# A change to a kernel

A Trainium2 kernel in Tile. Each change is traced through the code before it is run; then its result is given, and at the end why.

## The inputs

From the reference program:

~~~python
D_MODEL = 1024
BATCH = 1
SEQ = 256
DEPTH = 2
N_MIXERS = 2
N_META = 16
D_FF = 2816
CONV_WIDTH = 3
HEAD_DIM = 64
V_DIM = 2 * HEAD_DIM
N_HEADS = D_MODEL // (2 * HEAD_DIM)
ROT_DIM = HEAD_DIM // 4
ROPE_THETA = 500000.0
Q_BLOCK = 128
FRONT_PAD = Q_BLOCK - N_META
N_CONV_LAYERS = (DEPTH + N_MIXERS - 1) // N_MIXERS
N_ATTN_LAYERS = DEPTH // N_MIXERS
NORM_EPS = 1e-6
SUBLN_EPS = 1e-5
NEG_INF = -1e30
HGRN_HEADS = 4
HGRN_KEY = 128
HGRN_VAL = 128
HGRN_KW = HGRN_HEADS * HGRN_KEY
HGRN_VW = HGRN_HEADS * HGRN_VAL
HGRN_CHUNK = 64
POOL_WINDOWS = (2, 4, 8, 16)
POOL_GROUP = 128
POOL_WIDTH = POOL_GROUP * len(POOL_WINDOWS)
FOX_HEADS = 16
FOX_HEAD_DIM = 64
FOX_WIDTH = FOX_HEADS * FOX_HEAD_DIM
FOX_BLOCK = 128
EVEN_IN = 2 * HGRN_KW + 2 * HGRN_VW + 2 * POOL_WIDTH
EVEN_MIX = HGRN_VW + POOL_WIDTH
ODD_IN = 4 * FOX_WIDTH + FOX_HEADS
N_EVEN = (DEPTH + 1) // 2
N_ODD = DEPTH // 2
EPS = 1e-6
_drawn_inputs = setup_inputs
def setup_inputs(seed=0):
    out = dict(first_inputs(seed))
    for name, value in second_inputs(seed + 1).items():
        if name != "x":
            out[name + "_2"] = value
    return out
def setup_inputs(seed=0):
    import zlib
    import numpy as np
    out = dict(_drawn_inputs(seed))
    spreads = {}
    factors = {'attn_subln_g': 4.893,
     'ln_ffn2': 3.231,
     'norm_g_2': 5.641,
     'ada_b_2': 5.787,
     'hgrn_lb_2': 8.0,
     'hgrn_onorm_g_2': 8.0,
     'pool_scale_2': 8.0,
     'fox_b_f_2': 4.202,
     'fox_qnorm_g_2': 8.0,
     'fox_knorm_g_2': 8.0}
    for name, (base, spread) in spreads.items():
        noise = np.random.default_rng([zlib.crc32(name.encode()), seed]).standard_normal(out[name].shape)
        drawn = base * np.exp(spread * noise) if base else spread * noise
        out[name] = __import__('jax').numpy.asarray(drawn.astype(out[name].dtype))
    for name, factor in factors.items():
        out[name] = (out[name] * factor).astype(out[name].dtype)
    return out
~~~

## The kernel

This version passes the check below. Parts that the changes do not touch are left out, as marked.

~~~python
import math
from collections import deque
from contextlib import ExitStack
import numpy as np
import concourse.bass as bass
import concourse.tile as tile
from concourse import mybir
F32 = mybir.dt.float32
F32R = mybir.dt.float32r
BF16 = mybir.dt.bfloat16
U32 = mybir.dt.uint32
AF = mybir.ActivationFunctionType
ARS = AF.Abs_reciprocal_sqrt
ALU = mybir.AluOpType
AX = mybir.AxisListType
P = 128
D = 1024
KT = D // P
NMETA = 16
T = 272
TX = 256
DFF = 2816
FT = DFF // P
SUB = 16
UNIT = 8
NCHUNK = 201
NUNIT = 401
NH = 6
NL = 5
ROW = 320
AT = {"x1": 16, "h1": 0, "xc": 16, "x2": 12, "h2": 4, "x3": 20, "h3": 48, "xa": 16, "x4": 0, "h4": 0, "xe": 16, "xo": 16}
WARM_SUMS, WARM_NORM, WARM_START = 4, 14, 24
LAMBDA_INIT = 0.8 - 0.6 * math.exp(-0.3)
LEVELS = (1, 2, 4, 8, 16, 32, 64)
WINDOWS = (2, 4, 8, 16)
class Cols:
    def __init__(self):
        self.at, self.n = {}, 0
    def add(self, name, n):
        self.at[name] = (self.n, self.n + n)
        self.n += n
CV = Cols()
# ... lines 43 to 61 left out
CT = Cols()
# ... lines 63 to 70 left out
    def put(name, v):
        c, o = (CT, t) if name in CT.at else (CT2, t2)
        a, b = c.at[name]
        o[: v.shape[0], a:b] = v.reshape(v.shape[0], -1)
# ... lines 75 to 93 left out
        same = p[:, None] // (2 * m) == p[None, :] // (2 * m)
# ... lines 95 to 100 left out
class Weights:
    def __init__(self, nc, pool, src):
        self.nc, self.pool, self.src = nc, pool, src
        self.plan = []
        self.raw, self.h, self.l = {}, {}, {}
        self.c = self.hn = self.ln = 0
    def load(self, parts=(SUB,), between=None):
        t = self.pool.tile([P, SUB * P], F32, tag="raw", name=f"raw{self.c}", bufs=3)
        a = 0
        for n in parts:
            b = a + n * P
            self.nc.sync.dma_start(out=t[:, a:b], in_=self.src[self.c, :, a:b])
            a = b
            if between and (f := between.pop(0)):
                f()
        self.raw[self.c] = t
        self.c += 1
    def chunk(self, c):
        while self.c <= min(c + 1, NCHUNK - 1):
            self.load()
        return self.raw[c]
    def part(self, u):
        w = UNIT * P
        return self.chunk(u // 2)[:, (u % 2) * w : (u % 2 + 1) * w]
    def split(self, uh, ul):
        while self.hn <= min(uh, NUNIT - 1):
            u, self.hn = self.hn, self.hn + 1
            r = self.part(u)
            self.h[u] = self.pool.tile([P, UNIT * P], F32R, tag="wh", name=f"wh{u}", bufs=NH)
            self.nc.scalar.copy(self.h[u], r)
        while self.ln <= min(ul, NUNIT - 1):
            u, self.ln = self.ln, self.ln + 1
            r = self.part(u)
            self.l[u] = self.pool.tile([P, UNIT * P], F32R, tag="wl", name=f"wl{u}", bufs=NL)
            self.nc.vector.tensor_tensor(out=self.l[u], in0=r, in1=self.h[u].bitcast(F32), op=ALU.subtract)
    def ahead(self):
        u = (len(self.plan) - 1) // UNIT
        self.split(u + NH - 1, u + NL - 1)
    def half(self, a):
        if a == 0:
            self.h[0] = self.pool.tile([P, UNIT * P], F32R, tag="wh", name="wh0", bufs=NH)
            self.l[0] = self.pool.tile([P, UNIT * P], F32R, tag="wl", name="wl0", bufs=NL)
            self.hn = self.ln = 1
        s = slice(a * UNIT * P // 2, (a + 1) * UNIT * P // 2)
        r = self.part(0)[:, s]
        self.nc.scalar.copy(self.h[0][:, s], r)
        self.nc.vector.tensor_tensor(out=self.l[0][:, s], in0=r, in1=self.h[0][:, s].bitcast(F32), op=ALU.subtract)
    def take(self, key):
        i = len(self.plan)
        self.plan.append(key)
        u, s = divmod(i, UNIT)
        if s == 0 and u > 0:
            self.split(u + NH - 2, u + NL - 2)
        return self.h[u][:, s * P : (s + 1) * P], self.l[u][:, s * P : (s + 1) * P]
def build(tc, nc, ap, stop=99):
    V, A, G, PE, S = nc.vector, nc.scalar, nc.gpsimd, nc.tensor, nc.sync
    mult, add, sub = ALU.mult, ALU.add, ALU.subtract
    def stt(out, a, s, b, op0, op1, **k):
        V.scalar_tensor_tensor(out=out, in0=a, scalar=s, in1=b, op0=op0, op1=op1, **k)
    def tt(e, out, a, b, op):
        e.tensor_tensor(out=out, in0=a, in1=b, op=op)
    def ts(e, out, a, s1, op0, s2=None, op1=None):
        if op1 is None:
            e.tensor_scalar(out=out, in0=a, scalar1=s1, scalar2=None, op0=op0)
        else:
            e.tensor_scalar(out=out, in0=a, scalar1=s1, scalar2=s2, op0=op0, op1=op1)
    sets = {AF.Silu: "silu_and_others", AF.Sigmoid: "sigmoid_and_others", AF.Exp: "natural_log_exp_and_others", AF.Ln: "natural_log_exp_and_others", ARS: "abs_reciprocal_sqrt_and_small"}
    loaded = [None]
    def table(f):
        if f in sets and loaded[0] != sets[f]:
            loaded[0] = sets[f]
            A.preload_act_table_set(sets[f])
    def act(out, a, f, **k):
        table(f)
        A.activation(out=out, in_=a, func=f, **k)
    glob = tc.tile_pool(name="glob", bufs=1)
    psp = tc.tile_pool(name="psum", bufs=4, space=bass.MemoryType.PSUM)
    with glob as gp, psp as ps, tc.tile_pool(name="tmp", bufs=2) as tp, tc.manual_schedule():
        def acc(tag="acc"):
            return ps.tile([P, 512], F32, tag=tag, name=tag)
        block1 = ExitStack()
        bp = block1.enter_context(tc.tile_pool(name="block1", bufs=1))
        def tmp(tag, n=T, dt=F32, bufs=2, pool=None):
            return (pool or tp).tile([P, n], dt, tag=tag, name=tag, bufs=bufs)
        cv = gp.tile([P, CV.n], F32, name="cv")
        ct = gp.tile([P, CT.n], F32, name="ct")
        H = gp.tile([P, KT, T], F32, name="H")
        xparts = [gp.tile([P, KT * ROW], F32R, name=n) for n in ("xh", "xl")]
        xh = xl = None
        def rows(t, a, n):
            return t.rearrange("p (k t) -> p k t", t=ROW)[:, :, a : a + n]
        def place_x(a):
            nonlocal xh, xl
            xh, xl = (rows(t, a, T) for t in xparts)
        fs = bp.tile([P, KT, T], F32, name="fs")
        W = Weights(nc, gp, ap["wst"])
        lam0 = CV.at["lam"][0]
        S.dma_start(out=cv[:, :lam0], in_=ap["cvec"][:, :lam0])
        hk = lambda a, b: S.dma_start(out=H[:, a:b], in_=ap["xT"][:, a:b])
        table(ARS)
        hk(0, 1)
        W.load((4, 4, 8), between=[lambda: hk(1, 2), lambda: hk(2, 4), lambda: hk(4, 6)])
        W.load((8, 8), between=[lambda: hk(6, 8)])
        W.load()
        def cvc(name, j=0, n=1):
            a = CV.at[name][0] + j
            return cv[:, a : a + n]
        def ctc(name, a=0, n=None):
            lo, hi = CT.at[name]
            return ct[:, lo + a : (hi if n is None else lo + a + n)]
        ones, ident = ctc("ones"), ctc("ident")
        V.memset(ones, 1.0)
        sm = gp.tile([P, 16], F32, name="sm")
        V.memset(sm[:, 0:1], 1e-6)
        V.memset(sm[:, 1:2], 1e-5)
        V.memset(sm[:, 2:3], D * 1e-6)
        eps6, eps5, epsD = (sm[:, i : i + 1] for i in range(3))
        half = gp.tile([P, 4 * KT], F32, name="half")
        for n, (i, w) in enumerate(((0, "ffn1"), (0, "ffn2"), (1, "ffn1"), (1, "ffn2"))):
            ts(V, half[:, n * KT : (n + 1) * KT], cvc(f"{w}{i}1", 0, KT), 0.5, mult)
        mod = gp.tile([P, 2, 24], F32, name="mod")
        idle = gp.tile([P, 256], BF16, name="idle")
        G.memset(idle, 0.0)
        def warm(n):
            if n:
                p = acc("m")
                for _ in range(n):
                    PE.matmul(p[:, :256], idle[:, :P], idle, start=True, stop=True)
        def mm3(out, w, a, b, start, stop):
            PE.matmul(out, w[0], a, start=start, stop=False)
            PE.matmul(out, w[0], b, start=False, stop=False)
            PE.matmul(out, w[1], a, start=False, stop=stop)
        def ada(dp):
            cond = dp.tile([P, D], F32, name="cond")
            S.dma_start(out=cond, in_=ap["crep"])
            S.dma_start(out=ct[:, P:], in_=ap["ctab"])
            S.dma_start(out=cv[:, lam0:], in_=ap["cvec"][:, lam0:])
            steps = [(l, j) for l in range(2) for j in range(24)]
            raws = {}
            def load(i):
                if i < len(steps):
                    raws[i] = dp.tile([P, D], F32, tag="aw", name="aw", bufs=2)
                    S.dma_start(out=raws[i], in_=ap["ada"][steps[i]])
            load(0)
            yield
            yield
            act(cond, cond, AF.Silu)
            for i, (l, j) in enumerate(steps):
                load(i + 1)
                w = raws.pop(i)
                tt(G, w, w, cond, mult)
                yield
                act(w, w, AF.Copy, accum_out=mod[:, l, j : j + 1])
                if j == 23:
                    tt(V, mod[:, l], mod[:, l], cvc(f"adab{l}", 0, 24), add)
                yield
        identb, trib = gp.tile([P, P], BF16, name="identb"), gp.tile([P, P], BF16, name="trib")
        lam, lt = gp.tile([P, 4], F32, name="lam"), tmp("bt", bufs=3)[:, :64]
        lbt = gp.tile([P, 6, 4], F32, name="lbt")
        nlam, sg, qg8 = lam[:, 2:3], lam[:, 3:4], sm[:, 3:4]
        lb, oml = lbt[:, 4], lbt[:, 5]
        def mixer_constants():
            V.tensor_copy(identb, ident)
            V.tensor_copy(trib, ctc("tri"))
            ts(V, sg, cvc("subg"), 1.0 - LAMBDA_INIT, mult)
            ts(V, qg8, cvc("qg"), 0.125, mult)
            for e in range(2):
                tt(V, lt, cvc("lam", e * 128, 64), cvc("lam", e * 128 + 64, 64), mult)
                V.tensor_reduce(out=lam[:, e : e + 1], in_=lt, axis=AX.X, op=add)
            rows = [cvc(f"lb{i}", 0, 4) for i in range(3)]
            tt(V, lbt[:, 0], rows[0], rows[1], ALU.max)
            tt(V, lbt[:, 0], lbt[:, 0], rows[2], ALU.max)
            for i in range(3):
                tt(V, lbt[:, 1 + i], rows[i], lbt[:, 0], sub)
            act(lam[:, 0:2], lam[:, 0:2], AF.Exp)
            act(lbt[:, 1:4], lbt[:, 1:4], AF.Exp)
            tt(V, lam[:, 2:3], lam[:, 1:2], lam[:, 0:1], sub)
            ts(V, lam[:, 2:3], lam[:, 2:3], -LAMBDA_INIT, add)
            tt(V, lbt[:, 4], lbt[:, 1], lbt[:, 2], add)
            tt(V, lbt[:, 4], lbt[:, 4], lbt[:, 3], add)
            V.reciprocal(out=lbt[:, 4], in_=lbt[:, 4])
            tt(V, lbt[:, 4], lbt[:, 4], lbt[:, 1], mult)
            ts(V, lbt[:, 5], lbt[:, 4], -1.0, mult, 1.0, add)
        def root(out, src, dim, epscol, direct):
            if direct:
                act(out, src, ARS, scale=1.0 / dim, bias=epscol)
            else:
                act(out, src, AF.Ln, scale=1.0 / dim, bias=epscol)
                act(out, out, AF.Exp, scale=-0.5)
        def rstd_stages(src, n, dim, eps, epscol, tag="r", newton=V, pool=None, direct=False):
            w = max(n, T)
            s, r0, v = (tmp(f"rs{i}", w, pool=pool, bufs=1 if pool else 2)[:, :n] for i in range(3))
            r = tmp(tag, w, pool=pool)[:, :n]
            root(r0, src, dim, epscol, direct)
            ts(V, s, src, 1.0 / dim, mult, eps, add)
            yield
            if newton is V:
                tt(V, v, r0, r0, mult)
                stt(v, v, -0.5, s, mult, mult)
                stt(r, v, 1.5, r0, add, mult)
            else:
                tt(G, v, r0, r0, mult)
                tt(G, v, v, s, mult)
                ts(G, v, v, -0.5, mult, 1.5, add)
                tt(G, r, v, r0, mult)
            return r
        def rstd(*a, **k):
            g = rstd_stages(*a, **k)
            while True:
                try:
                    next(g)
                except StopIteration as e:
                    return e.value
        class Stats:
            def __init__(self, n):
                self.n, self.k, self.last = n, 0, None
                self.sacc = tmp("sacc")[:, :n]
            def add(self, src, last=False):
                if self.k == 0:
                    act(self.sacc, src, AF.Square)
                else:
                    sq = tmp("sq", bufs=3)[:, : self.n]
                    act(sq, src, AF.Square)
                    if last:
                        self.last = sq
                    else:
                        tt(G, self.sacc, self.sacc, sq, add)
                self.k += 1
            def sums(self):
                pm = acc("m")[:, : self.n]
                PE.matmul(pm, ones, self.sacc, start=True, stop=self.last is None)
                if self.last is not None:
                    PE.matmul(pm, ones, self.last, start=False, stop=True)
                return pm
        def post_tile(st, p, k, tok, gpost):
            st.add(p, k == KT - 1)
            act(fs[:, k, tok], p, AF.Copy, scale=gpost[:, k : k + 1])
        def boundary(st, tok, gpre, last=False, prologue=False, dst=None, at=None):
            if at is not None:
                place_x(at)
            n = tok.stop - tok.start
            dst = dst or tok
            first = st is not None and not last
            if first:
                fg, hg, x0 = (tmp(t, pool=bp)[:, :n] for t in ("f1", "f2", "f3"))
                ts(G, fg, fs[:, 0, tok], gpre[:, 0:1], mult, -16.0, mult)
                ts(G, hg, H[:, 0, tok], gpre[:, 0:1], mult)
            if st is not None:
                warm(WARM_SUMS)
                src = st.sums()
                warm(WARM_NORM)
                r0, v, r = (tmp(t)[:, :n] for t in ("rs1", "rs2", "r"))
                act(r0, src, ARS, scale=1.0, bias=epsD)
                if first:
                    tt(G, fg, fg, r0, mult)
                tt(V, v, r0, r0, mult)
                stt(v, src, D * 1e-6, v, add, mult)
                if first:
                    stt(fg, v, 3.0, fg, sub, mult)
                stt(r, v, 3.0, r0, sub, mult)
                if first:
                    tt(V, xh[:, 0, dst], fg, hg, add)
                    tt(G, x0, fg, hg, add)
            pre = Stats(n)
            def update(k):
                h = H[:, k, tok]
                if st is not None:
                    t = tmp("bt", bufs=3)[:, :n]
                    stt(t, fs[:, k, tok], -16.0, r, mult, mult)
                    tt(V, h, h, t, add)
                return h
            def low(k):
                if first and k == 0:
                    tt(G, xl[:, 0, dst], x0, xh[:, 0, dst].bitcast(F32), sub)
                else:
                    stt(xl[:, k, dst], H[:, k, tok], gpre[:, k : k + 1], xh[:, k, dst].bitcast(F32), mult, sub)
            for k in range(first, KT):
                h = update(k)
                if first and k == 1:
                    low(0)
                if not last:
                    act(xh[:, k, dst], h, AF.Copy, scale=gpre[:, k : k + 1])
                if prologue:
                    low(k)
                    if k < 2:
                        W.half(k)
                    elif k % 2 == 0:
                        W.split(k // 2, k // 2)
                elif not last and k > first:
                    low(k - 1)
                pre.add(h, last and k == KT - 1)
            if not last and not prologue:
                low(KT - 1)
            if first:
                pre.add(update(0))
            if prologue:
                W.split(NH - 2, NL - 2)
            return pre
        def pre_rstd(pre, n, direct=False):
            return rstd(pre.sums(), n, D, 1e-6, eps6, tag="rpre", direct=direct)
        active = []
        def slot():
            for g in list(active):
                if next(g, 1) == 1:
                    active.remove(g)
        def dense(keys, rhs, n, tag="acc"):
            p = acc(tag)[:, :n]
            for k, key in enumerate(keys):
                a, b = rhs(k)
                mm3(p, W.take(key), a, b, k == 0, k == len(keys) - 1)
                if k == 3 and active:
                    slot()
            return p
        def dense_group(keysets, rhs, n, order=None, tags=("acc",) * 4):
            pl = [acc(tags[i])[:, :n] for i in range(len(keysets))]
            nk = len(keysets[0])
            order = order or list(range(nk))
            for i, k in enumerate(order):
                a, b = rhs(k)
                if i:
                    for p, keys in zip(pl, keysets):
                        mm3(p, W.take(keys[k]), a, b, False, i == nk - 1)
                else:
                    ws = [W.take(keys[k]) for keys in keysets]
                    for part in range(2):
                        for p, w in zip(pl, ws):
                            PE.matmul(p, w[part], a, start=part == 0, stop=False)
                    for p, w in zip(pl, ws):
                        PE.matmul(p, w[0], b, start=False, stop=False)
                if active:
                    slot()
            return pl
        def xrhs(tok):
            return lambda k: (xh[:, k, tok], xl[:, k, tok])
        def ready_rhs(oh, ol, ready):
            def rhs(k):
                while k not in ready:
                    slot()
                return oh[:, k], ol[:, k]
            return rhs
        side = deque()
        def side_step():
            if side:
                try:
                    next(side[0])
                except StopIteration:
                    side.popleft()
        def ffn(i, name, tok, pre, gpost, between=None, at=0):
            n = tok.stop - tok.start
            with tc.tile_pool(name="ffn", bufs=1) as fp:
                hh, hl = (rows(fp.tile([P, FT * ROW], F32R, name=m), at, n) for m in ("hh", "hl"))
                gu = lambda half, j: [(f"{name}_w_gu", i, k, half * FT + j) for k in range(KT)]
                x = xrhs(tok)
                state = {}
                def part1(j, pg, pu):
                    t1 = tmp("f1", pool=bp)[:, :n]
                    tt(V, t1, pg, r, mult)
                    s = tmp("f2", pool=bp)[:, :n]
                    act(s, t1, AF.Silu)
                    tt(G, s, s, r, mult)
                    state[j] = (s, pu)
                def part2(j):
                    s, pu = state.pop(j)
                    hid = tmp("f3", pool=bp)[:, :n]
                    tt(V, hid, s, pu, mult)
                    act(hh[:, j], hid, AF.Copy)
                    tt(V, hl[:, j], hid, hh[:, j].bitcast(F32), sub)
                first = dense_group([gu(0, 0), gu(1, 0), gu(0, 1), gu(1, 1)], x, n, tags=("acc", "m", "acc", "m"))
                for j in range(2, FT):
                    pg = dense(gu(0, j), x, n)
                    if i or name == "ffn2" or j >= 8:
                        side_step()
                    if j == 2:
                        r = pre_rstd(pre, n, True)
                    pu = dense(gu(1, j), x, n, "m")
                    if j == 2:
                        part1(0, first[0], first[1])
                        part1(1, first[2], first[3])
                        part2(0)
                    part1(j, pg, pu)
                    part2(j - 1)
                if between is None:
                    table(ARS)
                part2(FT - 1)
                st = Stats(n)
                for m in range(KT):
                    if m == 1 and between:
                        between()
                        table(ARS)
                    p = dense([(f"{name}_w_down", i, k, m) for k in range(FT)], lambda k: (hh[:, k], hl[:, k]), n)
                    if m == KT - 1:
                        W.ahead()
                    post_tile(st, p, m, tok, gpost)
                    if m < KT - 1:
                        side_step()
                return st
        def out_proj(wname, rhs, n, finish, order=None, mid=None, ahead=True, tags=("acc",) * 4):
            keys = lambda m: [(wname, 0, k, m) for k in range(KT)]
            for m, p in enumerate(dense_group([keys(m) for m in range(4)], rhs, n, order, tags)):
                finish(m, p)
            for m in range(4, KT):
                p = dense(keys(m), rhs, n)
                if m == KT - 2 and mid:
                    table(mid)
                if m == KT - 1 and ahead:
                    W.ahead()
                finish(m, p)
        def conv(pre):
            tok = slice(0, T)
            with tc.tile_pool(name="conv", bufs=1) as cp:
                oh, ol = (rows(cp.tile([P, KT * ROW], F32R, name=m), 0, T) for m in ("oh", "ol"))
                ub = [cp.tile([P, T + 2], F32, name=f"ub{j}") for j in range(2)]
                for u in ub:
                    G.memset(u[:, 0:2], 0.0)
                x = xrhs(tok)
                keys = lambda part, j: [("conv_w_in", 0, k, part * KT + j) for k in range(KT)]
                def evac(j, pb, pc, px):
                    t1 = tmp("f1", pool=bp)
                    tt(V, t1, pc, r, mult)
                    t2 = tmp("f2", pool=bp)
                    tt(V, t2, t1, px, mult)
                    u = ub[j % 2]
                    tt(G, u[:, 2:], t2, r, mult)
                    br = tmp("f3", pool=bp)
                    tt(V, br, pb, r, mult)
                    yield
                    y = tmp("cy", pool=cp)
                    ts(V, y, u[:, 2:], cvc("convw2", j), mult)
                    stt(y, u[:, 1 : T + 1], cvc("convw1", j), y, mult, add)
                    stt(y, u[:, 0:T], cvc("convw0", j), y, mult, add)
                    m = tmp("cm", pool=cp)
                    tt(G, m, br, y, mult)
                    yield
                    yield
                    act(oh[:, j], m, AF.Copy)
                    yield
                    tt(V, ol[:, j], m, oh[:, j].bitcast(F32), sub)
                def start(*a):
                    g = evac(*a)
                    next(g)
                    active.append(g)
                first = dense_group([keys(0, 0), keys(1, 0), keys(2, 0), keys(0, 1)], x, T)
                for j in range(1, KT):
                    pb = dense(keys(0, j), x, T) if j > 1 else first.pop()
                    slot()
                    if j == 1:
                        r = pre_rstd(pre, T, True)
                    pc = dense(keys(1, j), x, T, "m")
                    slot()
                    px = dense(keys(2, j), x, T, "m")
                    side_step()
                    if j == 1:
                        start(0, *first)
                    start(j, pb, pc, px)
                st = Stats(T)
                out_proj("conv_w_out", lambda k: (oh[:, k], ol[:, k]), T, lambda m, p: post_tile(st, p, m, tok, cvc("mix01", 0, KT)), tags=("acc", "acc", "acc", "m"))
                return st
        def diff_attention(pre):
            full, tok = slice(0, T), slice(NMETA, T)
            with tc.tile_pool(name="attn", bufs=1) as cp:
                oh = cp.tile([P, KT, TX], F32R, name="aoh")
                ol = cp.tile([P, KT, TX], F32R, name="aol")
                C = cp.tile([P, T], F32, name="ropec")
                Sn = cp.tile([P, T], F32, name="ropes")
                swap = [i + 8 if i < 8 else i - 8 if i < 16 else i for i in range(32)]
                def raw(p, n, tag):
                    t = cp.tile([P, n], F32, tag=tag + "0", name=tag + "0", bufs=2)
                    act(t, p, AF.Copy)
                    return t
                qz = [[cp.tile([P, TX], F32, name=f"qz{b}{c}") for c in range(2)] for b in range(2)]
                am2 = [cp.tile([P, 2 * P], F32, name=f"atm{b}") for b in range(3)]
                vm2 = [cp.tile([P, P], F32, name=f"vtm{b}") for b in range(2)]
                for b in range(2):
                    G.memset(qz[b][0][64:], 0.0)
                    G.memset(qz[b][1][:64], 0.0)
                for t in am2 + vm2:
                    G.memset(t, 0.0)
                def rope(t, tk, n, tag, e=G, halves=None):
                    sh = tmp("sh", pool=cp)[:, :n]
                    V.stream_shuffle(out=sh, in_=t, mask=swap)
                    out = cp.tile([P, n], F32, tag=tag + "2", name=tag + "2", bufs=2)
                    tt(e, out, t, C[:, tk], mult)
                    tt(e, sh, sh, Sn[:, tk], mult)
                    if halves:
                        for c in range(2):
                            d = slice(64 * c, 64 * c + 64)
                            tt(e, halves[c][d], out[d], sh[d], add)
                        return halves
                    tt(e, out, out, sh, add)
                    return out
                vts = {}
                def values(h, v):
                    yield
                    if h == 0:
                        yield
                        yield
                    pv = acc("m")
                    PE.transpose(pv[:, 0:P], v[:, 16:144], ident)
                    PE.transpose(pv[:, P : 2 * P], v[:, 144:272], ident)
                    PE.transpose(pv[:16, 2 * P : 3 * P], v[:, 0:16], ident)
                    vt = cp.tile([P, 2 * P], F32, tag="vt", name="vt", bufs=2)
                    act(vt, pv[:, : 2 * P], AF.Copy)
                    act(vm2[h % 2][:16], pv[:16, 2 * P : 3 * P], AF.Copy)
                    if h < KT - 2:
                        yield
                    vts[h] = vt
                ks = {}
                def key(h, k0):
                    yield
                    ks[h] = rope(k0, full, T, "k")
                def head(h, q0):
                    fast = h == KT - 1
                    if h < KT - 1:
                        yield
                    q, k = rope(q0, tok, TX, "q", V if h == 0 else G, qz[h % 2]), ks.pop(h)
                    yield
                    yield
                    yield
                    yield
                    scs = [acc("m"), acc("m")]
                    ex0 = cp.tile([P, 2, 144], F32, tag="ex0", name="ex0", bufs=2)
                    ex1 = cp.tile([P, 2, T], F32, tag="ex1", name="ex1", bufs=2)
                    st4 = cp.tile([P, 12], F32, tag="st4", name="st4", bufs=2)
                    views = []
                    for tl in range(2):
                        for c in range(2):
                            nk = 144 + 128 * tl
                            sc = scs[c][:, tl * 144 : tl * 144 + nk]
                            PE.matmul(sc, q[c][:, tl * P : (tl + 1) * P], k[:, :nk], start=True, stop=False)
                            PE.matmul(sc[:, nk - P : nk], identb, trib, start=False, stop=True)
                            views.append((tl, c, sc))
                    for i, (tl, c, sc) in enumerate(views):
                        V.tensor_reduce(out=st4[:, i : i + 1], in_=sc, axis=AX.X, op=ALU.max, negate=True)
                    ts(V, st4[:, 0:4], st4[:, 0:4], 0.125, mult)
                    if not fast:
                        yield
                    for i, (tl, c, sc) in enumerate(views):
                        act((ex0 if tl == 0 else ex1)[:, c], sc, AF.Exp, bias=st4[:, i : i + 1], scale=0.125, accum_out=st4[:, 4 + i : 5 + i])
                    if not fast:
                        yield
                    V.reciprocal(out=st4[:, 8:12], in_=st4[:, 4:8])
                    ab = []
                    for tl, ex in ((0, ex0), (1, ex1)):
                        tt(V, st4[:, 9 + 2 * tl : 10 + 2 * tl], st4[:, 9 + 2 * tl : 10 + 2 * tl], nlam, mult)
                        ts(V, ex[:, 0], ex[:, 0], st4[:, 8 + 2 * tl : 9 + 2 * tl], mult)
                        stt(ex[:, 0], ex[:, 1], st4[:, 9 + 2 * tl : 10 + 2 * tl], ex[:, 0], mult, add)
                        ab.append(ex[:, 0])
                    yield
                    yield
                    yield
                    if h < KT - 2:
                        yield
                    pa, pb = acc("m"), acc("m")
                    for tl in range(2):
                        PE.transpose(pa[:, tl * P : (tl + 1) * P], ab[tl][:, 16:144], ident)
                        PE.transpose(pb[:16, tl * P : (tl + 1) * P], ab[tl][:, 0:16], ident)
                    PE.transpose(pa[:, 2 * P : 3 * P], ab[1][:, 144:272], ident)
                    at = cp.tile([P, 3 * P], F32, tag="at", name="at", bufs=3)
                    am = am2[h % 3]
                    act(at, pa[:, : 3 * P], AF.Copy)
                    act(am[:16], pb[:16, : 2 * P], AF.Copy)
                    yield
                    while h not in vts:
                        yield
                    vt = vts[h]
                    po = acc("m")[:, :TX]
                    PE.matmul(po, vt[:, 0:P], at[:, 0:TX], start=True, stop=False)
                    PE.matmul(po, vm2[h % 2], am, start=False, stop=False)
                    PE.matmul(po[:, P:], vt[:, P : 2 * P], at[:, TX:], start=False, stop=True)
                    sq = cp.tile([P, TX], F32, tag="osq", name="osq", bufs=1)
                    act(sq, po, AF.Square)
                    o = cp.tile([P, TX], F32, tag="o", name="o", bufs=2)
                    act(o, po, AF.Copy)
                    yield
                    pn = acc("m")[:, :TX]
                    PE.matmul(pn, ones, sq, start=True, stop=True)
                    if fast:
                        rn = rstd(pn, TX, P, 1e-5, eps5)
                    else:
                        rn = rstd(pn, TX, P, 1e-5, eps5, newton=G)
                        yield
                        if h < KT - 2:
                            yield
                    stt(o, o, sg, rn, mult, mult)
                    act(oh[:, h], o, AF.Copy)
                    if not fast:
                        yield
                    tt(V, ol[:, h], o, oh[:, h].bitcast(F32), sub)
                    ready.add(h)
                ready = set()
                x = xrhs(full)
                xq = xrhs(tok)
                keys = lambda part, j: [("attn_w_qkv", 0, k, part * KT + j) for k in range(KT)]
                def value(h, p):
                    v = cp.tile([P, T], F32, tag="v", name="v", bufs=2)
                    tt(V, v, p, r, mult)
                    active.append(values(h, v))
                pk, p0, pk1, p1 = dense_group([keys(1, 0), keys(0, 0), keys(1, 1), keys(0, 1)], x, T)
                r = pre_rstd(pre, T)
                q0, k0 = raw(p0[:, NMETA:], TX, "q"), raw(pk, T, "k")
                k1 = raw(pk1, T, "k")
                q1 = raw(p1[:, NMETA:], TX, "q")
                pv = dense(keys(2, 0), x, T, "m")
                tt(V, C, ctc("ropeC"), r, mult)
                tt(V, Sn, ctc("ropeS"), r, mult)
                ks[0] = rope(k0, full, T, "k")
                active.append(head(0, q0))
                active.append(key(1, k1))
                value(0, pv)
                slot()
                active.append(head(1, q1))
                for h in range(2, KT):
                    active.append(key(h, raw(dense(keys(1, h), x, T), T, "k")))
                    slot()
                    q1 = raw(dense(keys(0, h), xq, TX), TX, "q")
                    slot()
                    active.append(head(h, q1))
                    if h < KT - 3:
                        pv = dense(keys(2, h - 1), x, T)
                        value(h - 1, pv)
                for h in range(KT - 3 - 1, KT):
                    pv = dense(keys(2, h), x, T)
                    slot()
                    value(h, pv)
                st = Stats(TX)
                out_proj("attn_w_o", ready_rhs(oh, ol, ready), TX, lambda m, p: post_tile(st, p, m, tok, cvc("mix11", 0, KT)), mid=ARS, tags=("acc", "acc", "acc", "m"))
                assert not active
                return st
        tok2, cols2, N2 = slice(NMETA, T), slice(2, 2 + TX), 2 + TX
        x2 = lambda k: (xh[:, k, :N2], xl[:, k, :N2])
        A2 = gp.tile([P, 2, KT], F32, name="A2")
        sh2 = gp.tile([P, KT, 2], F32, name="sh2")
        def modulation(l):
            stt(A2[:, l], mod[:, l, KT : 2 * KT], 1.0, cvc(f"ng{l}", 0, KT), add, mult)
            V.tensor_copy(sh2, mod[:, l, :KT].unsqueeze(2).to_broadcast([P, KT, 2]))
            act(xh[:, :, 0:2], sh2, AF.Copy)
            tt(V, xl[:, :, 0:2], sh2, xh[:, :, 0:2].bitcast(F32), sub)
        evp = [None]
        def scaled(p, r):
            cc = tmp("cc", 1, bufs=6)
            V.tensor_copy(cc, p[:, 0:1])
            t = tmp("ev", TX, bufs=3, pool=evp[0])
            tt(V, t, p[:, cols2], r, mult)
            return t, cc
        def evac(p, r, use):
            t, cc = scaled(p, r)
            def later():
                yield
                use(t, cc)
            g = later()
            next(g)
            active.append(g)
        def even_mixer(pre):
            with tc.tile_pool(name="even", bufs=1) as cp:
                evp[0] = cp
                inner = ExitStack()
                hp = inner.enter_context(tc.tile_pool(name="hgrn", bufs=1))
                new = lambda name, *shape, dt=F32, **k: cp.tile([P, *shape], dt, name=name, **k)
                newh = lambda name, *shape, dt=F32, **k: hp.tile([P, *shape], dt, name=name, **k)
                lev = newh("lev", len(LEVELS), P)
                cnt = new("cnt", 4, TX)
                pw = new("pw", 4, P)
                a, b = CT2.at["lev"]
                S.dma_start(out=lev, in_=ap["ctab2"][:, a:b])
                a, b = CT2.at["cnt"]
                S.dma_start(out=cnt, in_=ap["ctab2"][:, a:b])
                S.dma_start(out=pw, in_=ap["poolw"])
                both = new("eo", 32 + 2 * KT * TX, dt=F32R)[:, 32:].rearrange("p (s k t) -> p s k t", s=2, t=TX)
                oh, ol = both[:, 0], both[:, 1]
                ready = set()
                sga, sgb = new("sga", 4, TX), new("sgb", 4, TX)
                kk, cum, q = newh("kk", 4, TX), newh("cum", 4, TX), newh("hq", 4, TX)
                vt = new("hvt", 4, 2, P)
                pm = new("hpm", 4, 2, P)
                pc = new("hpc", 4, P)
                pads = [new(f"pad{i}", 16 + TX) for i in range(4)]
                for t in pads:
                    G.memset(t[:, :16], 0.0)
                pads = [pads[:3], [pads[3]] + pads[1:3]]
                reset = newh("reset", 4 * TX, tag="hx", bufs=4)
                G.memset(reset, 1.0)
                G.memset(reset.rearrange("p (c t) -> p c t", t=64)[:, :, 0:1], 0.0)
                keys = lambda j: [("even_w_in_2", 0, k, j) for k in range(KT)]
                flat = lambda t: t.rearrange("p h t -> p (h t)")
                done = {"diagonal": 0, "q": 0, "levels": 0, "v": 0, "norms": 0}
                silu, raw = set(), []
                def split_o(k, o):
                    act(oh[:, k], o, AF.Copy)
                    yield
                    tt(V, ol[:, k], o, oh[:, k].bitcast(F32), sub)
                    ready.add(k)
                def pooled(j, pads, e):
                    yield
                    w, a = 1, 0
                    while w < WINDOWS[j]:
                        b = 1 if a != 1 else 2
                        tt(e, pads[b][:, 16:], pads[a][:, 16:], pads[a][:, 16 - w : 16 - w + TX], add)
                        a, w = b, 2 * w
                    t = new("pl", TX, tag="pl", bufs=3)
                    tt(e, t, pads[a][:, 16:], cnt[:, j], mult)
                    tt(e, t, t, pads[0][:, 16:], sub)
                    for _ in range(4):
                        yield
                    while (5, j) not in silu:
                        yield
                    pp = acc("m")[:, :TX]
                    PE.matmul(pp, pw[:, j], t, start=True, stop=True)
                    yield
                    stt(t, pp, cvc("pscale", j), sgb[:, j], mult, mult)
                    yield
                    yield from split_o(4 + j, t)
                cumf = flat(cum)
                todo = (1, 2, 4, 8, 16, 32, 64, 128)
                def gates():
                    yield
                    for h in range(4):
                        ts(V, cum[:, h], cum[:, h], oml[:, h : h + 1], mult, lb[:, h : h + 1], add)
                    ts(V, kk, cum, -1.0, mult, 1.0, add)
                    ts(V, cum, cum, 2.0**-63, ALU.max)
                    yield
                    act(cum, cum, AF.Ln)
                    yield
                    lf = newh("lf", 4, TX, tag="hx", bufs=4)
# ... lines 824 to 836 left out
                    hp2 = inner.enter_context(tc.tile_pool(name="hgrn_out", bufs=1))
# ... lines 838 to 841 left out
                def sides(e, x, m, side, src):
                    v4 = lambda t: t.rearrange("p h (b two m) -> p (h b) two m", two=2, m=m)
                    tt(e, v4(x)[:, :, side], v4(x)[:, :, side], v4(src)[:, :, side], mult)
# ... lines 845 to 891 left out
                def scores(hh, a, b):
                    p = acc("m")
                    for i in range(4):
                        h, s = 2 * hh + i // 2, slice(i % 2 * P, (i % 2 + 1) * P)
                        PE.matmul(p[:, i * P : (i + 1) * P], a[:, h, s], b[:, h, s], start=True, stop=True)
                    return pm[:, 2 * hh : 2 * hh + 2].rearrange("p h c t -> p (h c) t"), p.rearrange("p (i t) -> p i t", t=P)
                def diagonal():
                    while done["q"] < 4:
                        yield
                    yield
                    yield
                    for hh in range(2):
                        out, pv = scores(hh, kk, q)
                        tt(V, out, pv, ident.unsqueeze(1).to_broadcast([P, 4, P]), mult)
                    done["diagonal"] = 1
                def values(h, it):
                    yield
                    pt = acc("m")
                    for c in range(2):
                        PE.transpose(pt[:, c * P : (c + 1) * P], it[:, c * P : (c + 1) * P], ident)
                    act(vt[:, h].rearrange("p c t -> p (c t)"), pt[:, :TX], AF.Copy)
                    done["v"] += 1
                def gating():
                    while raw:
                        part, h = raw.pop(0)
                        t = (sga if part == 3 else sgb)[:, h]
                        act(t, t, AF.Silu)
                        silu.add((part, h))
                        yield
                def heads(h0, hp2):
# ... lines 922 to 927 left out
                    sq = hp2.tile([P, 2 * TX], F32, tag="hsq", name="hsq", bufs=2)
                    act(sq, po, AF.Square)
                    o = hp2.tile([P, 2 * TX], F32, tag="ho", name="ho", bufs=2)
                    act(o, po, AF.Copy)
# ... lines 932 to 990 left out
                def low(m):
                    stt(xl[:, m, cols2], H[:, m, tok2], A2[:, 1, m : m + 1], xh[:, m, cols2].bitcast(F32), mult, sub)
                def finish(m, p):
                    table(AF.Ln)
                    h = H[:, m, tok2]
                    stt(h, p, mod[:, 0, 2 * KT + m : 2 * KT + m + 1], h, mult, add)
                    if stop > 6:
                        g = A2[:, 1, m : m + 1]
                        if m:
                            low(m - 1)
                        act(xh[:, m, cols2], h, AF.Copy, scale=g)
                        pre.add(h)
                        if m == KT - 1:
                            low(m)
# ... lines 1005 to 1008 left out
        def odd_mixer(pre):
            with tc.tile_pool(name="odd", bufs=1) as cp:
                evp[0] = cp
                new = lambda name, *shape, dt=F32, **k: cp.tile([P, *shape], dt, name=name, **k)
# ... lines 1013 to 1022 left out
                row = lambda name, n=TX, dt=F32: cp.tile([16, n], dt, name=name)
# ... lines 1024 to 1026 left out
                nc2 = cp.tile([P, 384], F32R, name="nc2")
# ... lines 1028 to 1069 left out
                def values(j, v):
                    yield
                    pt = acc("m")
                    for c in range(2):
                        PE.transpose(pt[:, c * P : (c + 1) * P], v[:, c * P : (c + 1) * P], ident)
                    vt = new("fvt", 2, P, tag="fvt", bufs=3)
                    act(vt.rearrange("p c t -> p (c t)"), pt[:, :TX], AF.Copy)
                    yield
                    vts[j] = vt
# ... lines 1079 to 1170 left out
                def value(j):
                    def use(t, cc):
                        v = new("fv", TX, tag="fv", bufs=2)
                        act(v, t, AF.Identity, bias=cc)
                        active.append(values(j, v))
                    evac(dense(keys(2 * KT + j), x2, N2), r, use)
                    slot()
                for j in range(KT):
                    qk = new("qk", 2, TX, tag="qk", bufs=3)
                    sq = new("fsq", 2, TX, tag="fsq", bufs=2)
                    def use(t, cc, part, qk=qk, sq=sq):
                        act(sq[:, part], t, AF.Square, bias=cc)
                        act(qk[:, part], t, AF.Identity, bias=cc)
                    for part in range(2):
# ... lines 1185 to 1190 left out
                def finish(m, p):
                    h = H[:, m, tok2]
                    stt(h, p, mod[:, 1, 2 * KT + m : 2 * KT + m + 1], h, mult, add)
                    S.dma_start(out=ap["out"][:, m], in_=h)
# ... lines 1195 to 1245 left out
    def put(name, v):
        a, b = CV.at[name]
        cvec[: v.shape[0], a:b] = v
# ... lines 1249 to 1277 left out
def pack_weights(x, plan):
    names = sorted({(k[0], k[1]) for k in plan})
    tiles = {}
    for n, i in names:
        w = np.asarray(x[n])[i]
        if w.shape[1] % P:
            w = np.pad(w, ((0, 0), (0, P - w.shape[1] % P)))
        tiles[n, i] = w.reshape(w.shape[0] // P, P, w.shape[1] // P, P)
    wst = np.zeros((NCHUNK, P, SUB, P), np.float32)
    for i, (n, l, k, m) in enumerate(plan):
        wst[i // SUB, :, i % SUB] = tiles[n, l][k, :, m]
    return wst.reshape(NCHUNK, P, SUB * P)
def program(stop=99):
    import concourse.bacc as bacc
    nc = bacc.Bacc("TRN2", target_bir_lowering=False, num_devices=1)
    shapes = {
        "xT": (P, KT, T),
        "cvec": (P, CV.n),
        "ctab": (P, CT.n - P),
        "ctab2": (P, CT2.n),
        "ada": (2, 24, P, D),
        "crep": (P, D),
        "poolw": (P, 4, P),
        "wst": (NCHUNK, P, SUB * P),
    }
    ap = {n: nc.dram_tensor(n, s, F32, kind="ExternalInput").ap() for n, s in shapes.items()}
    ap["out"] = nc.dram_tensor("out", (P, KT, TX), F32, kind="ExternalOutput").ap()
    with tile.TileContext(nc) as tc:
        plan = build(tc, nc, ap, stop)
    return nc, plan
def kernel(**inputs):
    from concourse.bass_utils import run_bass_kernel_spmd
    nc, plan = program()
    arrays = pack_inputs(inputs)
    arrays["wst"] = pack_weights(inputs, plan)
    r = run_bass_kernel_spmd(nc, [arrays], core_ids=[0])
    o = r.results[0]["out"]
    return np.ascontiguousarray(o.transpose(2, 1, 0).reshape(1, TX, D))
~~~

## The check

Each version is built for the chip and then run in the instruction-level simulator with its race detector on. The run must end, and the outputs must be finite and agree with the reference within bounds. A version can fail by a data race, a semaphore race, a deadlock, NaN or inf, wrong values, a read of memory that it has not written, or a refusal by the build. The simulator fills memory that was never written with NaN and refuses most reads of bytes that still belong to an earlier tile. Tile gives a tile its slot at its first write; tiles of one tag take their slots in the order in which the code first writes them, while other ready work may be reordered; a deadlock over slots is found when the kernel is built.

## Change 1, to the kernel above

~~~diff
--- before.py
+++ after.py
@@ -299,7 +299,7 @@
                 stt(v, v, -0.5, s, mult, mult)
                 stt(r, v, 1.5, r0, add, mult)
             else:
-                tt(G, v, r0, r0, mult)
+                act(v, r0, AF.Square)
                 tt(G, v, v, s, mult)
                 ts(G, v, v, -0.5, mult, 1.5, add)
                 tt(G, r, v, r0, mult)
@@ -613,10 +613,8 @@
                     if h < KT - 1:
                         yield
                     q, k = rope(q0, tok, TX, "q", V if h == 0 else G, qz[h % 2]), ks.pop(h)
-                    yield
-                    yield
-                    yield
-                    yield
+                    for _ in range(5 if 0 < h < KT - 1 else 4):
+                        yield
                     scs = [acc("m"), acc("m")]
                     ex0 = cp.tile([P, 2, 144], F32, tag="ex0", name="ex0", bufs=2)
                     ex1 = cp.tile([P, 2, T], F32, tag="ex1", name="ex1", bufs=2)
@@ -660,6 +658,8 @@
                     act(at, pa[:, : 3 * P], AF.Copy)
                     act(am[:16], pb[:16, : 2 * P], AF.Copy)
                     yield
+                    if h < KT - 2:
+                        yield
                     while h not in vts:
                         yield
                     vt = vts[h]
~~~

### Trace

1. Hunks, in order.
 - `rstd_stages`, non-V branch: `tt(G, v, r0, r0, mult)` becomes `act(v, r0, AF.Square)`. It touches tags rs1 and rs2 in SBUF.
 - `head`: four yields after `rope` become five for h = 1..6 and stay four for h = 0 and 7. This moves the reads of `qz[h%2]` and tag k2, and the PSUM tag "m" tiles in `scs`.
 - `head`: one more yield after the copies into `at` and `am`, for h < 6. This moves the reads of `vts[h]`, `vm2[h%2]`, `am2[h%3]` and tag at.

2. Square. Is it legal and ordered? `r0` is written by `root`, also on ScalarE, and Tile tracks that read after write. Source and destination are F32 SBUF tiles of n columns. Square is absent from `sets`, so `table` does nothing, and `Stats.add` already uses the function. The following `tt(G, v, v, s, mult)` is a tracked cross-engine read. It closes.

3. Slot clock. Call the lone `slot()` after `value(0, pv)` S0. In iterations h = 2, 3, 4 each of the K dense, `slot()`, Q dense, `slot()` and V dense gives one slot: S1-5, S6-10, S11-15. Iterations 5, 6, 7 give S16-19, S20-23, S24-27. The tail loop gives S28-35. Resumption n of head 0 falls at S(n-1), head 1 at S(n), head 2 at S(4+n), then 9+n, 14+n, 19+n, 23+n and 27+n.

4. Second hunk: can `rope` of head h+2 overwrite `qz[h%2]` before head h's scores? Scores now fall at S5, 7, 11, 16, 21, 26, 30, 32. Ropes of heads 2..7 are at S6, 11, 16, 21, 25, 28, against scores of heads 0..5 at S5, 7, 11, 16, 21, 26. No rope precedes its predecessor's scores. It closes.

5. Tag k2, two slots. `key(h)` ropes at S3, 8, 13, 18, 22, 26 for h = 2..7, against scores of h-2 at S5, 7, 11, 16, 21, 26. At S26 head 5 stands before key 7 in `active`, so its matmuls come first. The key 2 case (S3 before S5) waits on GpSimd for PE. PE's `q` comes from V and its `k` from an earlier GpSimd op, so no cycle forms.

6. PSUM "m", four banks. Scores hold two for one slot. At S27 head 4 takes `pa, pb` while head 5 holds two: four in all, and the `pa, pb` copies precede head 5's exp on ScalarE. S17 and S22 look alike. `out_proj` holds one "m" from S36, when no scores are live. It closes.

7. Third hunk, head 0. Resumptions: 1 idle, 2 rope, 3-5 idle, 6 scores, 7 exp, 8 combine, 9-11 idle, 12 transposes and copies, 13 now idle, 14 `po`. So `po` for head 0 moves from S12 to S13.

8. Who writes `vm2[0]` and tag vt near there? `value(2)` is appended after S10. `values(2)` takes its first yield at S11; at S12 it runs `vt = cp.tile(... tag="vt", bufs=2)`, `act(vt, ...)`, `act(vm2[h % 2][:16], ...)`, with h % 2 = 0. Before the change head 0, first in `active`, issued `po` at S12 ahead of this. Now these writes precede head 0's reads.

9. Consequences. vt0 and vt1 fill both vt slots. `act(vt, ...)` for head 2 needs vt0 freed, which needs head 0's third matmul, `vt[:, P : 2 * P]`. That matmul follows `PE.matmul(po, vm2[h % 2], am, ...)` on PE and accumulates into the same `po`. The second matmul must wait for the most recent earlier write of `vm2[0]`, the ScalarE copy of `values(2)`. That copy stands behind the blocked `act(vt, ...)` in ScalarE's queue, which the Trainium skill (the PSUM page) describes as strict FIFO. The ring closes: vt2 copy, vt0 release, third matmul, second matmul, `vm2[0]` copy, vt2 copy.

10. Could a reorder escape? If the two ScalarE copies swapped, head 0 would multiply its meta-token scores by head 2's values: finite and wrong. The code sits under `tc.manual_schedule()`, which argues against a swap.

11. Remaining heads. vt3 is written at S17 after `po` 1 at S15. vt4, at S31, follows `po` 2 (S19); `am2` has three buffers, and am3 at S22 follows `po` 0 at S13. vt6 at S35 follows `po` 4 at S33. vt5 at S33 follows `po` 3 at S24. These hold; only head 0 against head 2 fails.

12. Forecast: the vt/`vm2[0]` cycle is met on every in-order schedule and found at build as a deadlock. Wrong values are the fallback if the copies could swap.

Verdict before the run: it deadlocks (chance of passing: 4 in 100).

### Result

The version deadlocked.

~~~text
DeadlockException: Deadlock detected!
Tile vt_9140 (needed by I-9141, InstActivation from kernel.py::175) is waiting for a slot of tag 'vt' (without tag= or offset=, a tile's tag is its name) of pool 'attn' (bufs=2); all of that tag's slots are held by vt_8837, vt_8982.
Tile raw126_9410 (needed by I-9411, InstDMACopy from kernel.py::112) is waiting for a slot of tag 'raw' of pool 'glob' (bufs=3); all of that tag's slots are held by raw123_9034, raw124_9144, raw125_9260.
If the tiles on a line above must be live at the same time, raise bufs= for their tag or give some of them another tag.
  line 1310, in kernel: nc, plan = program()
  line 1305, in program: with tile.TileContext(nc) as tc:
~~~

## Trying a fix

Steps 7 to 9 found this. vt_9140 is the vt tile of `values(2)`, and vt_8837 and vt_8982 are those of heads 0 and 1. The raw126_9410 line is the weight stream stopped behind the same ring. The unconditional-for-head-0 line is `if h < KT - 2:` before `while h not in vts:`.

~~~diff
--- before.py
+++ after.py
@@ -659,5 +659,5 @@
                     act(am[:16], pb[:16, : 2 * P], AF.Copy)
                     yield
-                    if h < KT - 2:
+                    if 0 < h < KT - 2:
                         yield
                     while h not in vts:
~~~

Head 0 issues `po` at S12 again, ahead of `values(2)` in `active`, so both reads precede the writes. Heads 1 to 5 keep the added yield: `po` falls at S15, 19, 24, 33, 35, against `values` of h+2 writing at S17, 31, 33, 35, 37. The `ex0`, `ex1`, `at` and `am2` reuses also stay ordered, the tightest being head 5 before head 7 at S32. The remaining risk is a miscounted slot or PSUM "m" tile that the first ring hid. Chance of passing: 90 in 100.

The patched version passed the check.

The run confirms that head 0's value product at S12 builds and passes, with the Square and the longer wait before scores in place; the patched version was not run on a chip. It cures the order of reads and writes. It gives up the added wait for head 0 alone. The try states the `raw` line as the same ring's effect, which is likely but not printed. A third buffer for both `vt` and `vm2` might also break the ring with the wait kept for head 0; that was not run.

## Why change 1 failed

Under `tc.manual_schedule()`, when no other slot of the tag can come free, the last reads of a rotating tile must not depend on work that stands in a queue behind the write that waits for its slot. The last reads of a reused buffer must stand in the code before the write of its next value. The rule comes from `bufs=2` on `vt`, the two buffers of `vm2` and the message. Before the change, head 0's product and the writes of `values(2)` shared S12, and head 0's earlier place in `active` put its reads first. The link through `vm2` is likely, as the message prints only the slot wait.

On a chip. The build stops while the instructions are being ordered, so no program exists and nothing reaches a chip.

The trace in hindsight. The forecast was right, and steps 7 to 9 decided it. Recounted, the score slots 5, 7, 11, 16, 21, 26, 30, 32 hold, as do the products of heads 1 to 5 at S15, S19, S24, S33 and S35. Step 11 leaves out the last head's `vt`: written at S37, after head 5's product at S35, so it also holds.

The failing run settles that the build finds the ring on the blocked `vt` copy; the `vm2` link stays likely. Step 10's swap rested on a guess about reordering and was not run. The overwrite it feared, head 2's values in `vm2[0]` before head 0 reads them, is absent from the patched version.

To carry over. When a yield is added to interleaved generators, recount for each head the slot of its last read of a rotating tile (`vt`, `bufs=2`) and of a reused buffer (`vm2[h % 2]`) against the slot where head h+2 writes them, and within one slot use the order of `active`.
